# A change to a kernel

A Trainium2 kernel in Tile for eight cores. Each change is traced through the code before it is run; then its result is given, and at the end why.

## The inputs

From the reference program:

~~~python
D_MODEL = 1024
BATCH = 1
SEQ = 2048
DEPTH = 1
N_MEM = 256
RMS_EPS = 1e-6
RG_HEADS = 8
RG_HEAD_DIM = 64
RG_W = RG_HEADS * RG_HEAD_DIM
CONV_WIDTH = 4
LRU_C = 8.0
DA_HEADS = 4
DA_HEAD_DIM = 64
DA_V_DIM = 2 * DA_HEAD_DIM
DA_W = DA_HEADS * DA_V_DIM
LAYER_INDEX = 1
LAMBDA_INIT = 0.8 - 0.6 * math.exp(-0.3 * (LAYER_INDEX - 1))
Q_BLOCK = 128
XA_HEADS = 4
XA_HEAD_DIM = 128
XA_W = XA_HEADS * XA_HEAD_DIM
D_MIX = RG_W + DA_W + XA_W
IN_SPLITS = [RG_W, RG_W,
             DA_HEADS * 2 * DA_HEAD_DIM, DA_HEADS * 2 * DA_HEAD_DIM,
             DA_W, DA_W,
             XA_W, XA_W]
D_IN = sum(IN_SPLITS)
kernel_name = "hymba_style_rglru_diffattn_memxattn_layer"
_first_inputs = setup_float32
_narrow_inputs = setup_float32
~~~

The reference program's inputs, by name, type and shape, before any split over the cores:

~~~text
x: bfloat16 [1, 2048, 1024]
mem: bfloat16 [1, 256, 1024]
g_pre: bfloat16 [1024]
g_mem: bfloat16 [1024]
w_in: bfloat16 [1024, 4096]
w_mem_kv: bfloat16 [1024, 1024]
conv_w: bfloat16 [4, 512]
conv_b: bfloat16 [512]
w_rg_a: bfloat16 [8, 64, 64]
b_rg_a: bfloat16 [512]
w_rg_x: bfloat16 [8, 64, 64]
b_rg_x: bfloat16 [512]
lru_lambda: bfloat16 [512]
lambda_q1: bfloat16 [64]
lambda_k1: bfloat16 [64]
lambda_q2: bfloat16 [64]
lambda_k2: bfloat16 [64]
g_subln: bfloat16 [128]
w_out: bfloat16 [1536, 1024]
g_post: bfloat16 [1024]
~~~

## The kernel

This version passes the check below.

~~~python
import math
import ml_dtypes
import numpy as np
from concourse import bass, mybir
from concourse.replica_groups import get_cc_xor_peer_info
F32 = mybir.dt.float32
BF = mybir.dt.bfloat16
I32 = mybir.dt.int32
AF = mybir.ActivationFunctionType
OP = mybir.AluOpType
AX = mybir.AxisListType
ET = mybir.EngineType
POOL = ET.Pool
LAMBDA_INIT = 0.8 - 0.6 * math.exp(-0.3 * 0)
EPS = 1e-6
RGX, RGG, DQ, DK, DV, DG, XQ, XG = range(8)
SAFE_PROD = (8.0 * 60.0) ** 2
NEG = -1e30
def input_shard_spec():
    return {}
def kernel(tc, ins, outs):
    from contextlib import ExitStack
    nc = tc.nc
    out = outs[0]
    x, mem = ins["x"], ins["mem"]
    sp, act, dve, pe, pool = nc.sync, nc.scalar, nc.vector, nc.tensor, nc.gpsimd
    pid = nc.partition_id()
    h = pid // 2
    j = pid % 2
    ident_np = np.eye(128, dtype=np.float32)
    tri_np = np.triu(np.ones((128, 128), dtype=np.float32))
    neg_np = (1.0 - np.tril(np.ones((128, 128), dtype=np.float32))) * NEG
    cbf = nc.inline_tensor(np.concatenate([ident_np, tri_np, neg_np], axis=1).astype(ml_dtypes.bfloat16), name="cbf_tab")
    jt = np.zeros((8, 128, 4), dtype=np.float32)
    for r in range(8):
        jt[r, :, 0] = r % 2
        jt[r, :, 1] = 1 - r % 2
        jt[r, :, 2] = (1 - r % 2) * NEG
    jtab = nc.inline_tensor(jt, name="j_tab")
    with ExitStack() as es:
        big = es.enter_context(tc.sbuf_pool(name="big", bufs=1))
        wk = es.enter_context(tc.sbuf_pool(name="wk", bufs=2))
        def T(shape, dt, name):
            return big.tile(shape, dt, name=name)
        k_par = [T([128, 1024], BF, f"k_par{m}") for m in range(2)]
        v_par = T([128, 8, 130], BF, "v_par")
        tail_par = T([128, 8, 4], BF, "tail_par")
        carr = T([128, 2, 16], F32, "carr")
        kmax = T([128, 2, 2], F32, "kmax")
        yRA = T([128, 2, 4, 2, 128], BF, "yRA")
        yRD = [T([128, 4, 128], BF, f"yRD{c}") for c in range(2)]
        G = [T([128, 8, 1024], BF, f"G{c}") for c in range(2)]
        consts = T([128, 384], BF, "consts")
        ident, tri, negm = consts[:, 0:128], consts[:, 128:256], consts[:, 256:384]
        jv = T([128, 4], F32, "jv")
        w = T([128, 8, 8, 128], BF, "w")
        wkv = T([128, 8, 2, 128], BF, "wkv")
        wo = T([128, 12, 1024], BF, "wo")
        prow_g = T([16, 128], BF, "prow_g")
        prow = T([16, 128], BF, "prow")
        lamr = T([128, 4, 64], BF, "lamr")
        wga = T([128, 128], BF, "wga")
        wgx = T([128, 128], BF, "wgx")
        gpost = T([128, 1024], BF, "gpost")
        xres = T([128, 2, 1024], BF, "xres")
        early_cm = tc.sbuf_pool(name="early", bufs=1)
        early = early_cm.__enter__()
        xn = early.tile([128, 8, 1024], BF, name="xn")
        memn = T([128, 2, 1024], BF, "memn")
        xv = x[0].rearrange("(i j p) d -> p j i d", j=2, p=128)
        wv = ins["w_in"].rearrange("(k p) (g h f) -> p k h g f", p=128, g=8, h=4)
        def load_x(q):
            sp.dma_start(out=xn[:, 2 * q : 2 * q + 2, :], in_=xv[:, bass.ds(j, 1), 2 * q : 2 * q + 2, :].rearrange("p a i d -> p (a i) d"))
        def load_w(g):
            sp.dma_start(out=w[:, :, g, :], in_=wv[:, :, bass.ds(h, 1), g, :].rearrange("p k a f -> p k (a f)"))
        act.dma_start(out=consts[:], in_=cbf[:, :])
        act.dma_start(out=prow_g[0:8, :], in_=ins["g_pre"].rearrange("(k p) -> k p", p=128))
        act.dma_start(out=prow_g[8:16, :], in_=ins["g_mem"].rearrange("(k p) -> k p", p=128))
        wkvv = ins["w_mem_kv"].rearrange("(k p) (g h f) -> p k h g f", p=128, g=2, h=4)
        load_x(0)
        load_x(1)
        load_x(2)
        load_w(RGX)
        load_x(3)
        for g in (DK, DV, DQ):
            load_w(g)
        sp.dma_start(out=memn[:], in_=mem[0].rearrange("(b p) d -> p b d", p=128))
        for g in range(2):
            sp.dma_start(out=wkv[:, :, g, :], in_=wkvv[:, :, bass.ds(h, 1), g, :].rearrange("p k a f -> p k (a f)"))
        for g in (XQ, RGG, DG, XG):
            load_w(g)
        wov = ins["w_out"].rearrange("(k p) d -> p k d", p=128)
        xr = x[0].rearrange("(c h j p) d -> p c h j d", c=2, h=4, j=2)
        xr4 = x[0].rearrange("(t a j b p) d -> t p a j b d", t=4, a=2, j=2, b=2)
        def load_wo(k):
            pool.memset(wo[0:1, k, 0:1], 0.0)
            sp.dma_start(out=wo[:, k : k + 2, :], in_=wov[:, k : k + 2, :])
        def load_post():
            pool.memset(gpost[0:1, 0:1], 0.0)
            sp.dma_start(out=gpost[:], in_=ins["g_post"].rearrange("(a f) -> a f", a=1).broadcast_to([128, 1024]))
            sp.dma_start(out=xres[:, 0, :], in_=xr[:, 0, bass.ds(h, 1), bass.ds(j, 1), :].rearrange("p a b d -> p (a b d)"))
            for t in (2, 3):
                src = xr4[t, :, bass.ds(pid // 4, 1), bass.ds(j, 1), bass.ds(h % 2, 1), :].rearrange("p a j b d -> p (a j b d)")
                sp.dma_start(out=xres[64 * t - 128 : 64 * t - 64, 1, :], in_=src)
        pool.dma_start(out=jv[:], in_=jtab[bass.ds(pid, 1), :, :].rearrange("a p f -> (a p) f"))
        pool.memset(prow[:], 0.0)
        pool.dma_start(out=prow[0:4, :], in_=ins["conv_w"][:, bass.ds(h * 128, 128)])
        for n, nm in enumerate(["conv_b", "b_rg_a", "b_rg_x", "lru_lambda"]):
            pool.dma_start(out=prow[4 + n : 5 + n, :], in_=ins[nm].rearrange("(a f) -> a f", a=1)[:, bass.ds(h * 128, 128)])
        pool.dma_start(out=prow[8:9, :], in_=ins["g_subln"].rearrange("(a f) -> a f", a=1))
        pool.memset(wga[:], 0.0)
        pool.memset(wgx[:], 0.0)
        for t, nm in ((wga, "w_rg_a"), (wgx, "w_rg_x")):
            for e in range(2):
                pool.dma_start(out=t[64 * e : 64 * e + 64, 64 * e : 64 * e + 64], in_=ins[nm][bass.ds(h * 2 + e, 1), :, :].rearrange("a p f -> (a p) f"))
        for n, nm in enumerate(["lambda_q1", "lambda_k1", "lambda_q2", "lambda_k2"]):
            pool.dma_start(out=lamr[:, n, :], in_=ins[nm].rearrange("(a f) -> a f", a=1).broadcast_to([128, 64]))
        eps_c = T([128, 1], F32, "eps_c")
        dve.memset(eps_c[:], EPS)
        c16 = T([128, 1], F32, "c16")
        dve.memset(c16[:], 0.0625)
        ind = T([128, 4], BF, "ind")
        dve.memset(ind[:], 0.0)
        dve.memset(ind[0:64, 0:1], 1.0)
        dve.memset(ind[64:128, 1:2], 1.0)
        dve.memset(ind[:, 2:3], 0.5 ** 0.5)
        ones3 = T([3, 1], BF, "ones3")
        dve.memset(ones3[:], 1.0)
        psS = es.enter_context(tc.psum_pool(name="psS", bufs=4))
        psO = es.enter_context(tc.psum_pool(name="psO", bufs=1))
        slots = {"n": 0, "all": True}
        def stile(dt=F32, n=512):
            slots["n"] += 1
            if slots["all"] and slots["n"] % 2:
                return psO.tile([128, n], dt, name="s_ps", tag=f"o{slots['n'] // 2 % 4}")
            return psS.tile([128, n], dt, name="s_ps", tag="s")
        hnT = T([128, 8, 1024], BF, "hnT")
        memT = T([128, 8, 256], BF, "memT")
        k_own = [T([128, 1024], BF, f"k_own{m}") for m in range(2)]
        v_own = T([128, 8, 130], BF, "v_own")
        tail_own = T([128, 8, 4], BF, "tail_own")
        qz = [T([128, 1024], BF, f"qz{m}") for m in range(2)]
        xqT = T([128, 1024], BF, "xqT")
        kmT = T([128, 256], BF, "kmT")
        vm = T([128, 2, 130], BF, "vm")
        sg = {g: T([128, 1024], BF, f"sg{g}") for g in (RGG, DG, XG)}
        rgx = T([128, 8, 132], BF, "rgx")
        yA = T([128, 2, 4, 2, 128], BF, "yA")
        yD = [T([128, 4, 128], BF, f"yD{c}") for c in range(2)]
        pool.memset(v_own[:, :, 128:130], 1.0)
        pool.memset(vm[:, :, 128:130], 1.0)
        for m in range(2):
            oh = slice(64 - 64 * m, 128 - 64 * m)
            for t in (k_own[m], k_par[m]):
                pool.memset(t[oh, :], 0.0)
                pool.memset(t[64 - 64 * m : 65 - 64 * m, :], 1.0)
        ss = T([128, 16], F32, "ss")
        rst = T([128, 16], F32, "rst")
        pG = T([128, 16], F32, "pG")
        gpre, gmem = pG[:, 0:8], pG[:, 8:16]
        def blk(t, b0, n, f=128):
            return t.rearrange("p (b f) -> p b f", f=f)[:, b0 : b0 + n, :]
        def rsqrt_mean(o, s, n):
            act.activation(o, s, AF.Ln, scale=1.0 / n, bias=eps_c[:])
            act.activation(o, o, AF.Exp, scale=-0.5)
        def norm_stats(src, blks, base, late=False):
            hb = []
            for n, b in enumerate(blks):
                sq = wk.tile([128, 1024], BF, name="sqk", tag="sqk")
                col = ss[:, base + b : base + b + 1]
                if n % 2 and not late:
                    dve.scalar_tensor_tensor(sq[:], src[:, b, :], 1.0, src[:, b, :], OP.mult, OP.mult, accum_out=col)
                else:
                    act.activation(sq[:], src[:, b, :], AF.Square, accum_out=col)
                if n % 2:
                    rsqrt_mean(rst[:, base + b - 1 : base + b + 1], ss[:, base + b - 1 : base + b + 1], 1024)
                    for bb in (b - 1, b):
                        t = src[:, bb, :] if late else early.tile([128, 1024], BF, name="hn", tag="hn", bufs=4)
                        dve.tensor_scalar(t if late else t[:], src[:, bb, :], rst[:, base + bb : base + bb + 1], None, OP.mult)
                        hb.append(t)
            return hb
        def norm_tr(hb, dstT, g, col0, late=False):
            W = len(hb) * 128
            for dk in range(8):
                ps = stile(BF, 1024)
                for b, t in enumerate(hb):
                    pe.transpose(ps[:, b * 128 : b * 128 + 128], t[:, dk * 128 : dk * 128 + 128], ident)
                o = dstT[:, dk, col0 : col0 + W]
                if dk % 2 and not late:
                    act.activation(o, ps[:, 0:W], AF.Copy, scale=g[:, dk : dk + 1])
                else:
                    dve.tensor_scalar(o, ps[:, 0:W], g[:, dk : dk + 1], None, OP.mult)
        def projT(g, hf):
            ps = stile()
            for dk in range(8):
                pe.matmul(ps[:], w[:, dk, g, :], hnT[:, dk, hf * 512 : hf * 512 + 512], start=dk == 0, stop=dk == 7)
            return ps
        def gate_half(g, hf, ps=None):
            ps = ps or projT(g, hf)
            th = wk.tile([128, 512], BF, name="th", tag="th")
            act.activation(th[:], ps[:], AF.Tanh, scale=0.5)
            dve.scalar_tensor_tensor(sg[g][:, hf * 512 : hf * 512 + 512], th[:], 1.0, ps[:], OP.add, OP.mult)
        def gate(g):
            for hf in range(2):
                gate_half(g, hf)
        def proj_k(hf):
            cs = slice(hf * 512, hf * 512 + 512)
            ps = projT(DK, hf)
            act.copy(k_own[0][0:64, cs], ps[0:64, :])
            dve.tensor_copy(k_own[1][64:128, cs], ps[64:128, :])
        def proj_v(hf):
            ps = stile()
            for b in range(4):
                for dk in range(8):
                    pe.matmul(ps[:, b * 128 : b * 128 + 128], hnT[:, dk, (4 * hf + b) * 128 : (4 * hf + b) * 128 + 128], w[:, dk, DV, :], start=dk == 0, stop=dk == 7)
            dve.tensor_copy(v_own[:, 4 * hf : 4 * hf + 4, 0:128], blk(ps[:], 0, 4))
        def proj_x(hf):
            ps = projT(RGX, hf)
            act.copy(rgx[:, 4 * hf : 4 * hf + 4, 4:132], blk(ps[:], 0, 4))
            act.copy(tail_own[:, 4 * hf : 4 * hf + 4, :], blk(ps[:], 0, 4)[:, :, 124:128])
        es.enter_context(tc.manual_schedule())
        act.preload_act_table_set("natural_log_exp_and_others")
        pps = stile(BF, 1024)
        pe.transpose(pps[:, 0:16], prow_g[:], ident[0:16, 0:16])
        dve.tensor_copy(pG[:], pps[:, 0:16])
        hb = norm_stats(xn, (0, 1, 2, 3), 0)
        norm_tr(hb, hnT, gpre, 0)
        hb = norm_stats(xn, (4, 5, 6, 7), 0)
        proj_x(0)
        proj_k(0)
        norm_tr(hb, hnT, gpre, 512)
        early_cm.__exit__(None, None, None)
        rgp = es.enter_context(tc.sbuf_pool(name="rgp", bufs=1, reuse_waits="tile"))
        def R(shape, dt, name):
            return rgp.tile(shape, dt, name=name)
        proj_x(1)
        with tc.collective(
            replica_groups=[list(range(8))],
            shared_outs=[k_par[0][:], k_par[1][:], v_par[:], tail_par[:], carr[:], kmax[:], yRA[:], yRD[0][:], yRD[1][:], G[0][:], G[1][:]],
            sems=11,
        ) as cc:
            s_t, s_kv, s_c, s_a, s_y0, s_y1, s_y2, s_g0, s_g1, s_g2, s_g3 = cc.sems
            s_y = (s_y0, s_y1, s_y2)
            def arms():
                for arm in tc.SwitchCoreId([POOL], n=256):
                    def peer(x, arm=arm):
                        p = get_cc_xor_peer_info(arm.logical, x, node_id_4=arm.node_id_4)
                        return p, bin(p.peer_dma_mask).count("1")
                    yield arm, arm.logical % 8, peer
            def send(p, dst, src, sem):
                cc.remote_dma(dst, src, remote_sem=sem, pid=p.peer_pid, routing_id=p.peer_routing_id, dma_engine_mask=p.peer_dma_mask)
            for arm, me, peer in arms():
                p, n = peer(1)
                send(p, tail_par[:], tail_own[:], s_t)
                cc.wait_inc(s_t, n, acquire=[tail_par[:]])
            for m in range(2):
                pool.memset(qz[m][64 - 64 * m : 128 - 64 * m, :], 0.0)
            pT = T([128, 16], F32, "pT")
            pps = stile(BF, 1024)
            pe.transpose(pps[:, 0:16], prow[:], ident[0:16, 0:16])
            dve.tensor_copy(pT[:], pps[:, 0:16])
            cw = pT[:, 0:4]
            cb, ba, bx, lrl, gsub = (pT[:, 4 + n : 5 + n] for n in range(5))
            drv = T([128, 8], F32, "drv")
            ba2, bx2, m4sp, m512sp, gs4, lamn, m8sp = (drv[:, n : n + 1] for n in range(7))
            dve.tensor_scalar(ba2, ba, 0.5, None, OP.mult)
            dve.tensor_scalar(bx2, bx, 0.5, None, OP.mult)
            sp1 = T([128, 4], F32, "sp1")
            dve.tensor_scalar(sp1[:, 2:3], lrl, -1.0, 0.0, OP.mult, OP.max)
            dve.scalar_tensor_tensor(sp1[:, 0:1], sp1[:, 2:3], 2.0, lrl, OP.mult, OP.add)
            act.activation(sp1[:, 1:2], sp1[:, 0:1], AF.Exp, scale=-1.0)
            act.activation(sp1[:, 1:2], sp1[:, 1:2], AF.Ln, bias=1.0)
            dve.tensor_add(sp1[:, 3:4], sp1[:, 1:2], sp1[:, 2:3])
            dve.tensor_scalar(m4sp, sp1[:, 3:4], -4.0, None, OP.mult)
            dve.tensor_scalar(m8sp, sp1[:, 3:4], -8.0, None, OP.mult)
            dve.tensor_scalar(m512sp, sp1[:, 3:4], -512.0, None, OP.mult)
            dve.tensor_scalar(gs4, gsub, 0.5 * (1.0 - LAMBDA_INIT), None, OP.mult)
            lp = T([128, 2, 64], F32, "lp")
            ls = T([128, 2], F32, "ls")
            for n in range(2):
                dve.tensor_mul(lp[:, n, :], lamr[:, 2 * n, :], lamr[:, 2 * n + 1, :])
            dve.tensor_reduce(ls[:], lp[:], AX.X, OP.add)
            act.activation(ls[:], ls[:], AF.Exp)
            dve.tensor_sub(lamn, ls[:, 1:2], ls[:, 0:1])
            dve.tensor_scalar(lamn, lamn, -LAMBDA_INIT, None, OP.add)
            proj_k(1)
            tps = T([128, 9, 4], BF, "tps")
            dve.memset(tps[:, 0, :], 0.0)
            dve.tensor_copy(tps[:, 1:9, :], tail_par[:])
            hal = T([128, 8, 4], F32, "hal")
            dve.tensor_scalar(hal[:], tps[:, 0:8, :], jv[:, 1:2], None, OP.mult)
            dve.scalar_tensor_tensor(rgx[:, :, 0:4], tps[:, 1:9, :], jv[:, 0:1], hal[:], OP.mult, OP.add)
            xc = R([128, 8, 128], F32, "xc")
            xcb = R([128, 1024], BF, "xcb")
            dve.tensor_scalar(xc[:], rgx[:, :, 4:132], cw[:, 3:4], cb, OP.mult, OP.add)
            for k in (2, 1, 0):
                o = xc[:] if k else blk(xcb[:], 0, 8)
                dve.scalar_tensor_tensor(o, rgx[:, :, 1 + k : 129 + k], cw[:, k : k + 1], xc[:], OP.mult, OP.add)
            bq = T([128, 8], F32, "bq")
            nk = T([128, 8], F32, "nk")
            def norms2(pair, col):
                sk = wk.tile([128, 1024], BF, name="sqk", tag="sqk")
                for m in range(2):
                    hr = slice(64 * m, 64 * m + 64)
                    pool.tensor_mul(sk[hr, :], pair[m][hr, :], pair[m][hr, :])
                def mm():
                    ps = stile()
                    for b in range(8):
                        pe.matmul(ps[:, 2 * b : 2 * b + 2], sk[:, b * 128 : b * 128 + 128], ind[:, 0:2], start=True, stop=True)
                    dve.tensor_reduce(col, ps[:, 0:16].rearrange("p (b m) -> p m b", m=2), AX.X, OP.max)
                return mm
            def norms1(src, n, col):
                sk = wk.tile([128, 1024], BF, name="sqk", tag="sqk")
                pool.tensor_mul(sk[:, 0 : 128 * n], src, src)
                def mm():
                    ps = stile()
                    for b in range(n):
                        pe.matmul(ps[:, b : b + 1], sk[:, b * 128 : b * 128 + 128], ind[:, 2:3], start=True, stop=True)
                    dve.tensor_reduce(col, ps[:, 0:n], AX.X, OP.max)
                return mm
            mm_k = norms2(k_own, kmax[:, 0, :])
            hb = norm_stats(memn, (0, 1), 8, True)
            proj_v(0)
            proj_v(1)
            def proj_q(hf):
                ps = projT(DQ, hf)
                act.copy(qz[0][0:64, hf * 512 : hf * 512 + 512], ps[0:64, :])
                dve.tensor_copy(qz[1][64:128, hf * 512 : hf * 512 + 512], ps[64:128, :])
            proj_q(0)
            mm_k()
            load_wo(0)
            for arm, me, peer in arms():
                p, n = peer(1)
                for m in range(2):
                    hr = slice(64 * m, 64 * m + 64)
                    send(p, k_par[m][hr, :], k_own[m][hr, :], s_kv)
                send(p, v_par[:], v_own[:], s_kv)
                send(p, kmax[:, 1, :], kmax[:, 0, :], s_kv)
            proj_q(1)
            mm_q = norms2(qz, bq[:, 0:2])
            load_wo(2)
            cown = T([128, 16], F32, "cown")
            def rg_gate(wg, b2, th):
                for hf in range(2):
                    ps = stile()
                    pe.matmul(ps[:], wg[:], xcb[:, hf * 512 : hf * 512 + 512], start=True, stop=True)
                    act.activation(th[:, hf * 512 : hf * 512 + 512], ps[:], AF.Tanh, scale=0.5, bias=b2)
            thr = R([128, 1024], F32, "thr")
            thi = R([128, 1024], BF, "thi")
            a = R([128, 8, 128], F32, "a")
            a2 = R([128, 1024], F32, "a2")
            u = R([128, 8, 128], F32, "u")
            hs = xc[:].rearrange("p b f -> p (b f)")
            af, uf = a[:].rearrange("p b f -> p (b f)"), u[:].rearrange("p b f -> p (b f)")
            rg_gate(wga, ba2, thr)
            rg_gate(wgx, bx2, thi)
            dve.scalar_tensor_tensor(uf, thi[:], 1.0, xcb[:], OP.add, OP.mult)
            act.activation(a2[:], thr[:], AF.Exp, scale=m8sp, bias=m8sp)
            act.preload_act_table_set("natural_log_exp_and_others")
            dve.tensor_scalar(a2[:], a2[:], 1.0 - 2.0 ** -24, None, OP.min)
            act.activation(a2[:], a2[:], AF.Ln, scale=-0.0625, bias=c16[:])
            act.activation(a2[:], a2[:], AF.Exp, scale=0.5)
            act.activation(af, thr[:], AF.Exp, scale=m4sp, bias=m4sp)
            dve.tensor_reduce(cown[:, 0:8], blk(thr[:], 0, 8), AX.X, OP.add)
            act.activation(cown[:, 0:8], cown[:, 0:8], AF.Exp, scale=m4sp, bias=m512sp)
            for hf in range(2):
                ps = projT(XQ, hf)
                dve.tensor_copy(xqT[:, hf * 512 : hf * 512 + 512], ps[:])
            mm_x = norms1(xqT[:], 8, bq[:, 2:3])
            mm_q()
            norm_tr(hb, memT, gmem, 0, True)
            ps = stile()
            for dk in range(8):
                pe.matmul(ps[:, 0:256], wkv[:, dk, 0, :], memT[:, dk, :], start=dk == 0, stop=dk == 7)
            act.copy(kmT[:], ps[:, 0:256])
            ps = stile()
            for b in range(2):
                for dk in range(8):
                    pe.matmul(ps[:, b * 128 : b * 128 + 128], memT[:, dk, b * 128 : b * 128 + 128], wkv[:, dk, 1, :], start=dk == 0, stop=dk == 7)
            act.copy(vm[:, :, 0:128], blk(ps[:], 0, 2))
            mm_m = norms1(kmT[:], 2, nk[:, 2:3])
            for arm, me, peer in arms():
                cc.wait_inc(s_kv, 4 * peer(1)[1], acquire=[k_par[0][:], k_par[1][:], v_par[:], kmax[:, 1, :]])
            kx = T([3, 4], F32, "kx")
            kok = T([3, 1], BF, "kok")
            flag = T([1, 1], I32, "flag")
            def flag_maxima():
                dve.tensor_max(nk[:, 0:2], kmax[:, 0, :], kmax[:, 1, :])
                kqb = T([128, 2, 32], BF, "kqb")
                dve.memset(kqb[:], 0.0)
                dve.tensor_copy(kqb[:, 0, 0:3], nk[:, 0:3])
                dve.tensor_copy(kqb[:, 1, 0:3], bq[:, 0:3])
                tp = stile(BF, 1024)
                for n in range(2):
                    pe.transpose(tp[0:32, n * 128 : n * 128 + 128], kqb[:, n, :], ident)
                return tp
            def flag_check(tp):
                dve.tensor_reduce(kx[:, 0:2], tp[0:3, 0:256].rearrange("p (n f) -> p n f", f=128), AX.X, OP.max)
                dve.tensor_mul(kx[:, 2:3], kx[:, 0:1], kx[:, 1:2])
                dve.tensor_scalar(kok[:], kx[:, 2:3], SAFE_PROD, None, OP.is_lt)
                ps = stile()
                pe.matmul(ps[0:1, 0:1], ones3[:], kok[:], start=True, stop=True)
                act.copy(flag[:], ps[0:1, 0:1])
            def yA_parts(c, t):
                if c == 0:
                    return [(yA[:, 0, :, t, :], 0, 4, 128)]
                return [(yA[:, 1, :, t, 64 * e : 64 * e + 64], 8 + 4 * e, 4, 64) for e in range(2)]
            def rg_carry():
                cseq = T([128, 2, 8, 2], F32, "cseq")
                for k in range(2):
                    dve.tensor_copy(cseq[:, k, :, :], carr[:, :, 8 * k : 8 * k + 8].rearrange("p j b -> p b j"))
                cst = T([128, 18], F32, "cst")
                dve.memset(cst[:, 0:1], 0.0)
                dve.tensor_tensor_scan(cst[:, 1:17], cseq[:, 0, :, :].rearrange("p b j -> p (b j)"), cseq[:, 1, :, :].rearrange("p b j -> p (b j)"), 0.0, OP.mult, OP.add)
                cin = T([128, 8, 1], F32, "cin")
                cs2 = cst[:].rearrange("p (b j) -> p b j", j=2)
                dve.tensor_scalar(cin[:], cs2[:, 0:8, 0:1], jv[:, 1:2], None, OP.mult)
                dve.scalar_tensor_tensor(cin[:], cs2[:, 0:8, 1:2], jv[:, 0:1], cin[:], OP.mult, OP.add)
                dve.tensor_mul(cin[:], cin[:], a0[:])
                dve.tensor_add(u[:, :, 0:1], u[:, :, 0:1], cin[:])
            def rg_finish():
                dve.tensor_tensor_scan(hs, af, uf, 0.0, OP.mult, OP.add)
            def rg_gated():
                for o, lo, n, f in yA_parts(0, 0) + yA_parts(1, 0):
                    pool.tensor_mul(o, blk(hs, lo, n, f), blk(sg[RGG][:], lo, n, f))
            XS = 128.0 ** -0.5
            PX = [[T([128, 512], BF, f"PX{c}{m}") for m in range(2)] for c in range(2)]
            def xattn_parts(c):
                P = PX[c]
                ox = wk.tile([128, 4, 128], BF, name="ox", tag="ox")
                def probs():
                    for m in range(2):
                        ps = stile()
                        pe.matmul(ps[:], kmT[:, m * 128 : m * 128 + 128], xqT[:, c * 512 : c * 512 + 512], start=True, stop=True)
                        act.activation(P[m][:], ps[:], AF.Exp, scale=XS)
                def probs_safe():
                    for q in range(4):
                        ps = stile()
                        pe.matmul(ps[:, 0:256], xqT[:, c * 512 + q * 128 : c * 512 + q * 128 + 128], kmT[:], start=True, stop=True)
                        mx = wk.tile([128, 1], F32, name="mx", tag="mx")
                        dve.tensor_reduce(mx[:], ps[:, 0:256], AX.X, OP.max)
                        dve.tensor_scalar(mx[:], mx[:], -XS, None, OP.mult)
                        pq = wk.tile([128, 256], BF, name="pq", tag="pq")
                        act.activation(pq[:], ps[:, 0:256], AF.Exp, scale=XS, bias=mx[:])
                        pt = stile(BF, 1024)
                        for m in range(2):
                            pe.transpose(pt[:, m * 128 : m * 128 + 128], pq[:, m * 128 : m * 128 + 128], ident)
                        for m in range(2):
                            dve.tensor_copy(P[m][:, q * 128 : q * 128 + 128], pt[:, m * 128 : m * 128 + 128])
                def weighted():
                    for qq in range(2):
                        o = stile()
                        for q in range(2):
                            for m in range(2):
                                pe.matmul(o[:, q * 129 : q * 129 + 129], P[m][:, (2 * qq + q) * 128 : (2 * qq + q) * 128 + 128], vm[:, m, 0:129], start=m == 0, stop=m == 1)
                        rx = wk.tile([128, 2], F32, name="rx", tag="rx")
                        dve.reciprocal(rx[:], o[:, 0:258].rearrange("p (q f) -> p q f", f=129)[:, :, 128])
                        o3 = o[:, 0:258].rearrange("p (q f) -> p q f", f=129)[:, :, 0:128]
                        dve.tensor_mul(ox[:, 2 * qq : 2 * qq + 2, :], o3, rx[:].unsqueeze(2).broadcast_to([128, 2, 128]))
                def gated():
                    tp = stile(BF, 1024)
                    for q in range(4):
                        pe.transpose(tp[:, q * 128 : q * 128 + 128], ox[:, q, :], ident)
                    for o, lo, n, f in yA_parts(c, 1):
                        dve.scalar_tensor_tensor(o, blk(tp[:], lo - c * (512 // f), n, f), 0.5, blk(sg[XG][:], lo, n, f), OP.mult, OP.mult)
                return probs, probs_safe, weighted, gated
            xa = [xattn_parts(c) for c in range(2)]
            mm_x()
            dve.tensor_mul(uf, uf, a2[:])
            mm_m()
            tp = flag_maxima()
            ps = projT(RGG, 0)
            flag_check(tp)
            a0 = T([128, 8, 1], F32, "a0")
            dve.tensor_copy(a0[:], a[:, :, 0:1])
            dve.memset(a[:, :, 0:1], 0.0)
            dve.tensor_tensor_scan(hs, af, uf, 0.0, OP.mult, OP.add)
            dve.tensor_copy(cown[:, 8:16], blk(hs, 0, 8)[:, :, 127])
            for arm, me, peer in arms():
                tot = 0
                for xx in (0, 1):
                    p, n = peer(xx)
                    send(p, carr[:, me % 2, :], cown[:], s_c)
                    tot += n
                cc.wait_inc(s_c, tot, acquire=[carr[:]])
            for k in (8, 10, 4, 6):
                load_wo(k)
            load_post()
            gate_half(RGG, 0, ps)
            gate_half(RGG, 1)
            xa[0][0]()
            xa[1][0]()
            fv = nc.values_load(flag[:], engines=[ET.PE, ET.Activation, ET.DVE], min_val=0, max_val=3)
            with tc.If(fv < 3):
                for c in range(2):
                    xa[c][1]()
                for m in range(2):
                    row = 64 - 64 * m
                    zt = wk.tile([128, 1024], BF, name="zt", tag="sqk")
                    dve.memset(zt[:], 0.0)
                    for b in range(8):
                        mx4 = wk.tile([128, 8], F32, name="mx4", tag="mx4")
                        dve.memset(mx4[:], NEG)
                        for s, kk in ((0, k_own[m]), (1, k_par[m])):
                            for g0 in range(0, b + 1, 4):
                                nb = min(4, b + 1 - g0)
                                ps = stile()
                                pe.matmul(ps[:, 0 : nb * 128], qz[m][:, b * 128 : b * 128 + 128], kk[:, g0 * 128 : (g0 + nb) * 128], start=True, stop=True)
                                full = nb if g0 + nb <= b else nb - 1
                                slot = 4 * s + 2 * (g0 // 4)
                                if full:
                                    dve.tensor_reduce(mx4[:, slot : slot + 1], ps[:, 0 : full * 128], AX.X, OP.max)
                                if full < nb:
                                    dg = wk.tile([128, 128], F32, name="dg", tag="dg")
                                    pd = ps[:, full * 128 : full * 128 + 128]
                                    if s == 0:
                                        dve.tensor_add(dg[:], pd, negm)
                                    else:
                                        dve.tensor_scalar(dg[:], pd, jv[:, 2:3], None, OP.add)
                                    dve.tensor_reduce(mx4[:, slot + 1 : slot + 2], dg[:], AX.X, OP.max)
                        mm = wk.tile([128, 1], F32, name="mm", tag="mm")
                        dve.tensor_reduce(mm[:], mx4[:], AX.X, OP.max)
                        dve.tensor_scalar(zt[:, b * 128 + row : b * 128 + row + 1], mm[:], -1.0, None, OP.mult)
                    tp = stile(BF, 1024)
                    for b in range(8):
                        pe.transpose(tp[:, b * 128 : b * 128 + 128], zt[:, b * 128 : b * 128 + 128], ident)
                    dve.tensor_copy(qz[m][row : row + 1, :], tp[row : row + 1, :])
            slots["all"] = False
            oT = blk(thr[:], 0, 8)
            ob = blk(xcb[:], 0, 8)
            s1 = T([128, 16], F32, "s1")
            def combine(q, O):
                last = q >= 6
                r = wk.tile([128, 2], F32, name="r", tag="r")
                t = wk.tile([128, 128], F32, name="t", tag="t")
                osq = wk.tile([128, 128], F32, name="osq", tag="osq")
                o = oT[:, q, :]
                dve.reciprocal(r[:], O[:, 0:258].rearrange("p (q f) -> p q f", f=129)[:, :, 128])
                if last:
                    act.activation(t[:], O[:, 0:128], AF.Copy, scale=r[:, 0:1])
                else:
                    dve.tensor_scalar(t[:], O[:, 0:128], r[:, 0:1], None, OP.mult)
                dve.tensor_scalar(r[:, 1:2], r[:, 1:2], lamn, None, OP.mult)
                dve.scalar_tensor_tensor(o, O[:, 129:257], r[:, 1:2], t[:], OP.mult, OP.add)
                if last:
                    act.activation(osq[:], o, AF.Square, accum_out=s1[:, q : q + 1])
                else:
                    dve.scalar_tensor_tensor(osq[:], o, 1.0, o, OP.mult, OP.mult, accum_out=s1[:, q : q + 1])
            def norm(q0, n):
                rsqrt_mean(s1[:, 8 + q0 : 8 + q0 + n], s1[:, q0 : q0 + n], 128)
                for q in range(q0, q0 + n):
                    dve.tensor_scalar(ob[:, q, :], oT[:, q, :], s1[:, 8 + q : 9 + q], None, OP.mult)
            def gated(q0, n):
                tp = stile(BF, 1024)
                for q in range(n):
                    pe.transpose(tp[:, q * 128 : q * 128 + 128], ob[:, q0 + q, :], ident)
                dve.scalar_tensor_tensor(yD[q0 // 4][:, q0 % 4 : q0 % 4 + n, :], blk(tp[:], 0, n), gs4, blk(sg[DG][:], q0, n), OP.mult, OP.mult)
            def scores(t, i, s):
                off = max(i - 2 * t, 0) * 128
                W = 256 - off
                kk = k_own if s == 0 else k_par
                P = wk.tile([128, 512], BF, name="P1", tag="P1", bufs=8)
                S = stile()
                for m in range(2):
                    pe.matmul(S[:, m * W : m * W + W], kk[m][:, i * 128 : i * 128 + 128], qz[m][:, t * 256 + off : t * 256 + 256], start=True, stop=True)
                act.activation(P[:, 0 : 2 * W], S[:, 0 : 2 * W], AF.Exp, scale=0.125)
                if i >= 2 * t:
                    d = P[:, 0 : 2 * W].rearrange("p (m w) -> p m w", m=2)[:, :, 0:128]
                    if s == 0:
                        (pool if t < 2 else dve).tensor_mul(d, d, tri.unsqueeze(1).broadcast_to([128, 2, 128]))
                    else:
                        (pool if t < 2 else dve).tensor_scalar(d, d, jv[:, 0:1], None, OP.mult)
                return P
            def values(t, O, i, s, P):
                v = v_own if s == 0 else v_par
                q0 = max(i - 2 * t, 0)
                W = 256 - 128 * q0
                for q in range(q0, 2):
                    for m in range(2):
                        lo = m * W + (q - q0) * 128
                        pe.matmul(O[q][:, m * 129 : m * 129 + 129], P[:, lo : lo + 128], v[:, i, 0:129], start=i == 0 and s == 0 and m == 0, stop=i == 2 * t + q and s == 1, skip_group_check=True)
            AHEAD = 6
            NORM_LAG, GATE_LAG = 3, 6
            def dattn(extra, after):
                units = [(t, i, s) for t in range(4) for i in range(2 * t + 2) for s in (0, 1)]
                events = [(at, n, f) for n, (at, f) in enumerate(extra)]
                Ps, Os = {}, {}
                total = len(units) + AHEAD
                for n in range(total):
                    if n < len(units):
                        Ps[n] = scores(*units[n])
                    for _, _, f in sorted((e for e in events if e[0] == n), key=lambda e: e[1]):
                        f()
                    p = n - AHEAD
                    if p >= 0:
                        t, i, s = units[p]
                        if t not in Os:
                            Os[t] = [psO.tile([128, 512], F32, name=f"o{q}", tag=f"o{2 * (t % 2) + q}") for q in range(2)]
                        values(t, Os[t], i, s, Ps.pop(p))
                        if s == 1 and i >= 2 * t:
                            combine(i, Os[t][i - 2 * t])
                            if i % 2 and t:
                                q0, nq = ((0, 4), (4, 2), (6, 2))[t - 1]
                                events += [
                                    (n + NORM_LAG, len(events), lambda q0=q0, nq=nq: norm(q0, nq)),
                                    (n + GATE_LAG, len(events) + 1, lambda q0=q0, nq=nq: gated(q0, nq)),
                                    (n + GATE_LAG, len(events) + 2, lambda t=t: after(t)),
                                ]
                for _, _, f in sorted((e for e in events if e[0] >= total), key=lambda e: (e[0], e[1])):
                    f()
            def exchange_A():
                for arm, me, peer in arms():
                    for c in range(2):
                        for hx in range(4):
                            p, n = peer(2 * hx)
                            send(p, yRA[:, c, me // 2, :, :], yA[:, c, (me // 2) ^ hx, :, :], s_a)
                    cc.wait_inc(s_a, 2 * sum(peer(2 * hx)[1] for hx in range(4)), acquire=[yRA[:]])
            def exchange(k):
                for arm, me, peer in arms():
                    for hx in range(4):
                        p, n = peer(2 * hx)
                        hh = (me // 2) ^ hx
                        if k == 0:
                            send(p, yRD[0][:, me // 2, :], yD[0][:, hh, :], s_y[0])
                        else:
                            e = k - 1
                            send(p, yRD[1][:, me // 2, 64 * e : 64 * e + 64], yD[1][:, 2 * e + hh // 2, 64 * (hh % 2) : 64 * (hh % 2) + 64], s_y[k])
            def received(k, peer):
                dst = yRD[0][:] if k == 0 else yRD[1][:, :, 64 * k - 64 : 64 * k]
                cc.wait_inc(s_y[k], sum(peer(2 * hx)[1] for hx in range(4)), acquire=[dst])
            def outproj_A(c, hf, ps, types=(0, 1)):
                for t in types:
                    for hh in range(4):
                        pe.matmul(ps[:], yRA[:, c, hh, t, :], wo[:, 8 * t + hh, hf * 512 : hf * 512 + 512], start=t + hh == 0, stop=False, skip_group_check=True)
            def outproj_D(k, hf, ps):
                pr = RANGES[k]
                for hh in range(4):
                    pe.matmul(ps[pr, :], yRD[min(k, 1)][:, hh, pr], wo[:, 4 + hh, hf * 512 : hf * 512 + 512], start=False, stop=hh == 3, skip_group_check=True)
            RANGES = (slice(0, 128), slice(0, 64), slice(64, 128))
            t1s = [wk.tile([128, 1024], BF, name="t1", tag="sqk") for _ in range(2)]
            ov0 = out[0].rearrange("(c r p) d -> c p r d", c=2, r=8)
            ov1 = out[0].rearrange("(t r p) d -> t p r d", t=4, r=8)
            class Finish:
                def __init__(self, k):
                    self.k, self.c, self.pr = k, min(k, 1), RANGES[k]
                    self.sy = wk.tile([128, 4], F32, name="sy", tag="sy", bufs=3)
                    self.t1 = t1s[self.c]
                    self.y = [None, None]
                def square(self, hf, ps):
                    sq = wk.tile([128, 512], BF, name="sq", tag="sq")
                    y = wk.tile([128, 512], F32, name="yg", tag="yg")
                    act.activation(sq[self.pr, :], ps[self.pr, :], AF.Square, accum_out=self.sy[self.pr, hf : hf + 1])
                    if hf:
                        self.total()
                    dve.tensor_mul(y[self.pr, :], ps[self.pr, :], gpost[self.pr, hf * 512 : hf * 512 + 512])
                    self.y[hf] = y
                def total(self):
                    sy = self.sy[self.pr, :]
                    dve.tensor_add(sy[:, 2:3], sy[:, 0:1], sy[:, 1:2])
                def scale(self):
                    sy = self.sy[self.pr, :]
                    act.activation(sy[:, 3:4], sy[:, 2:3], AF.Ln, scale=1.0 / 1024, bias=eps_c[self.pr, :])
                    act.activation(sy[:, 3:4], sy[:, 3:4], AF.Exp, scale=-0.5)
                def emit(self, hf):
                    pr, t1 = self.pr, self.t1
                    cs = slice(hf * 512, hf * 512 + 512)
                    dve.scalar_tensor_tensor(t1[pr, cs], self.y[hf][pr, :], self.sy[pr, 3:4], xres[pr, self.c, cs], OP.mult, OP.add)
                def gather(self, p, me, hf, sem):
                    cs = slice(hf * 512, hf * 512 + 512)
                    slot = me if self.k == 0 else me // 4 * 4 + me % 2 * 2 + me // 2 % 2
                    send(p, G[self.c][self.pr, slot, cs], self.t1[self.pr, cs], sem)
                def gathered(self, peer, me, hfs, sem):
                    if me == 0:
                        cs = slice(hfs[0] * 512, hfs[-1] * 512 + 512)
                        cc.wait_inc(sem, len(hfs) * sum(peer(xx)[1] for xx in range(8)), acquire=[G[self.c][self.pr, :, cs]])
                def store(self, cols, ranks=slice(0, 8), eng=sp):
                    src = G[self.c][self.pr, ranks, cols]
                    dst = ov1[self.k + 1] if self.k else ov0[0]
                    eng.dma_start(out=dst[:, ranks, cols], in_=src, cond=pid == 0)
            f = [Finish(k) for k in range(3)]
            cur = {}
            extra = []
            def burst0(hf, part):
                if part == 0:
                    cur[hf] = stile()
                if part < 2:
                    outproj_A(0, hf, cur[hf], (part,))
                else:
                    outproj_D(0, hf, cur[hf])
                    f[0].square(hf, cur[hf])
            def send0():
                for arm, me, peer in arms():
                    p, n = peer(me)
                    for hf in range(2):
                        f[0].gather(p, me, hf, s_g0)
                    received(1, peer)
                    f[0].gathered(peer, me, (0, 1), s_g0)
                f[0].store(slice(0, 1024), slice(0, 4))
            def send1():
                for arm, me, peer in arms():
                    p, n = peer(me)
                    for hf in range(2):
                        f[1].gather(p, me, hf, s_g1)
            tok = T([1, 64], F32, "tok")
            tok2 = T([1, 64], F32, "tok2")
            def after(t):
                exchange(t - 1)
                if t == 1:
                    for arm, me, peer in arms():
                        received(0, peer)
            extra += [
                (0, lambda: gate_half(XG, 0)),
                (1, xa[0][2]),
                (2, lambda: gate_half(XG, 1)),
                (3, xa[1][2]),
                (4, lambda: gate_half(DG, 0)),
                (6, lambda: gate_half(DG, 1)),
                (6, lambda: act.preload_act_table_set("natural_log_exp_and_others")),
                (7, rg_carry),
                (8, rg_finish),
                (9, xa[0][3]),
                (11, xa[1][3]),
                (12, rg_gated),
                (12, exchange_A),
            ]
            for hf in range(2):
                for part in range(3):
                    extra.append((26 + 3 * hf + part, lambda hf=hf, part=part: burst0(hf, part)))
            extra += [(33, f[0].scale), (34, lambda: f[0].emit(0)), (35, lambda: f[0].emit(1)), (36, send0)]
            pp = [None, None]
            def tail_A(hf):
                pp[hf] = psO.tile([128, 512], F32, name="pp", tag=f"o{hf}")
                outproj_A(1, hf, pp[hf])
            extra.append((47, lambda: tail_A(0)))
            dattn(extra, after)
            pool.memset(tok[:], 0.0)
            sp.dma_start(out=tok2[:], in_=tok[:])
            f[0].store(slice(0, 1024), slice(4, 8))
            tail_A(1)
            for hf in range(2):
                outproj_D(1, hf, pp[hf])
                f[1].square(hf, pp[hf])
            f[1].scale()
            f[1].emit(0)
            f[1].emit(1)
            for arm, me, peer in arms():
                received(2, peer)
            send1()
            for hf in range(2):
                outproj_D(2, hf, pp[hf])
                f[2].square(hf, pp[hf])
            f[2].scale()
            for arm, me, peer in arms():
                f[1].gathered(peer, me, (0, 1), s_g1)
            f[1].store(slice(0, 1024))
            for hf, sem in ((0, s_g2), (1, s_g3)):
                f[2].emit(hf)
                for arm, me, peer in arms():
                    p, n = peer(me)
                    f[2].gather(p, me, hf, sem)
                    f[2].gathered(peer, me, (hf,), sem)
                f[2].store(slice(hf * 512, hf * 512 + 512))
~~~

## The check

Each version is built for the chip and then run in the instruction-level simulator with its race detector on. The run must end, and the outputs must be finite and agree with the reference within bounds. A version can fail by a data race, a semaphore race, a deadlock, NaN or inf, wrong values, a read of memory that it has not written, or a refusal by the build. The simulator fills memory that was never written with NaN and refuses most reads of bytes that still belong to an earlier tile. Tile gives a tile its slot at its first write; tiles of one tag take their slots in the order in which the code first writes them, while other ready work may be reordered; a deadlock over slots is found when the kernel is built.

## Change 1, to the kernel above

~~~diff
--- before.py
+++ after.py
@@ -354,20 +354,20 @@
             af, uf = a[:].rearrange("p b f -> p (b f)"), u[:].rearrange("p b f -> p (b f)")
             rg_gate(wga, ba2, thr)
             rg_gate(wgx, bx2, thi)
+            act.activation(a2[:], thr[:], AF.Exp, scale=m8sp, bias=m8sp)
             dve.scalar_tensor_tensor(uf, thi[:], 1.0, xcb[:], OP.add, OP.mult)
-            act.activation(a2[:], thr[:], AF.Exp, scale=m8sp, bias=m8sp)
+            dve.tensor_reduce(cown[:, 0:8], blk(thr[:], 0, 8), AX.X, OP.add)
+            dve.tensor_scalar(a2[:], a2[:], 1.0 - 2.0 ** -24, None, OP.min)
+            gate(RGG)
             act.preload_act_table_set("natural_log_exp_and_others")
-            dve.tensor_scalar(a2[:], a2[:], 1.0 - 2.0 ** -24, None, OP.min)
             act.activation(a2[:], a2[:], AF.Ln, scale=-0.0625, bias=c16[:])
             act.activation(a2[:], a2[:], AF.Exp, scale=0.5)
             act.activation(af, thr[:], AF.Exp, scale=m4sp, bias=m4sp)
-            dve.tensor_reduce(cown[:, 0:8], blk(thr[:], 0, 8), AX.X, OP.add)
             act.activation(cown[:, 0:8], cown[:, 0:8], AF.Exp, scale=m4sp, bias=m512sp)
             for hf in range(2):
                 ps = projT(XQ, hf)
                 dve.tensor_copy(xqT[:, hf * 512 : hf * 512 + 512], ps[:])
             mm_x = norms1(xqT[:], 8, bq[:, 2:3])
-            mm_q()
             norm_tr(hb, memT, gmem, 0, True)
             ps = stile()
             for dk in range(8):
@@ -405,6 +405,7 @@
                 if c == 0:
                     return [(yA[:, 0, :, t, :], 0, 4, 128)]
                 return [(yA[:, 1, :, t, 64 * e : 64 * e + 64], 8 + 4 * e, 4, 64) for e in range(2)]
+            a0 = T([128, 8, 1], F32, "a0")
             def rg_carry():
                 cseq = T([128, 2, 8, 2], F32, "cseq")
                 for k in range(2):
@@ -465,31 +466,32 @@
                         dve.scalar_tensor_tensor(o, blk(tp[:], lo - c * (512 // f), n, f), 0.5, blk(sg[XG][:], lo, n, f), OP.mult, OP.mult)
                 return probs, probs_safe, weighted, gated
             xa = [xattn_parts(c) for c in range(2)]
+            mm_q()
             mm_x()
-            dve.tensor_mul(uf, uf, a2[:])
             mm_m()
             tp = flag_maxima()
-            ps = projT(RGG, 0)
-            flag_check(tp)
-            a0 = T([128, 8, 1], F32, "a0")
-            dve.tensor_copy(a0[:], a[:, :, 0:1])
-            dve.memset(a[:, :, 0:1], 0.0)
-            dve.tensor_tensor_scan(hs, af, uf, 0.0, OP.mult, OP.add)
-            dve.tensor_copy(cown[:, 8:16], blk(hs, 0, 8)[:, :, 127])
-            for arm, me, peer in arms():
-                tot = 0
-                for xx in (0, 1):
-                    p, n = peer(xx)
-                    send(p, carr[:, me % 2, :], cown[:], s_c)
-                    tot += n
-                cc.wait_inc(s_c, tot, acquire=[carr[:]])
-            for k in (8, 10, 4, 6):
-                load_wo(k)
-            load_post()
-            gate_half(RGG, 0, ps)
-            gate_half(RGG, 1)
+            dve.tensor_mul(uf, uf, a2[:])
             xa[0][0]()
             xa[1][0]()
+            flag_check(tp)
+            slots["n"] += slots["n"] % 2
+            xg0 = projT(XG, 0)
+            slots["all"] = False
+            def rg_local():
+                dve.tensor_copy(a0[:], a[:, :, 0:1])
+                dve.memset(a[:, :, 0:1], 0.0)
+                dve.tensor_tensor_scan(hs, af, uf, 0.0, OP.mult, OP.add)
+                dve.tensor_copy(cown[:, 8:16], blk(hs, 0, 8)[:, :, 127])
+                for arm, me, peer in arms():
+                    tot = 0
+                    for xx in (0, 1):
+                        p, n = peer(xx)
+                        send(p, carr[:, me % 2, :], cown[:], s_c)
+                        tot += n
+                    cc.wait_inc(s_c, tot, acquire=[carr[:]])
+                for k in (8, 10, 4, 6):
+                    load_wo(k)
+                load_post()
             fv = nc.values_load(flag[:], engines=[ET.PE, ET.Activation, ET.DVE], min_val=0, max_val=3)
             with tc.If(fv < 3):
                 for c in range(2):
@@ -525,7 +527,6 @@
                     for b in range(8):
                         pe.transpose(tp[:, b * 128 : b * 128 + 128], zt[:, b * 128 : b * 128 + 128], ident)
                     dve.tensor_copy(qz[m][row : row + 1, :], tp[row : row + 1, :])
-            slots["all"] = False
             oT = blk(thr[:], 0, 8)
             ob = blk(xcb[:], 0, 8)
             s1 = T([128, 16], F32, "s1")
@@ -567,9 +568,9 @@
                 if i >= 2 * t:
                     d = P[:, 0 : 2 * W].rearrange("p (m w) -> p m w", m=2)[:, :, 0:128]
                     if s == 0:
-                        (pool if t < 2 else dve).tensor_mul(d, d, tri.unsqueeze(1).broadcast_to([128, 2, 128]))
+                        (pool if t == 1 else dve).tensor_mul(d, d, tri.unsqueeze(1).broadcast_to([128, 2, 128]))
                     else:
-                        (pool if t < 2 else dve).tensor_scalar(d, d, jv[:, 0:1], None, OP.mult)
+                        (pool if t == 1 else dve).tensor_scalar(d, d, jv[:, 0:1], None, OP.mult)
                 return P
             def values(t, O, i, s, P):
                 v = v_own if s == 0 else v_par
@@ -709,17 +710,18 @@
                     for arm, me, peer in arms():
                         received(0, peer)
             extra += [
-                (0, lambda: gate_half(XG, 0)),
+                (0, lambda: gate_half(XG, 0, xg0)),
+                (0, rg_local),
                 (1, xa[0][2]),
                 (2, lambda: gate_half(XG, 1)),
                 (3, xa[1][2]),
                 (4, lambda: gate_half(DG, 0)),
                 (6, lambda: gate_half(DG, 1)),
                 (6, lambda: act.preload_act_table_set("natural_log_exp_and_others")),
-                (7, rg_carry),
+                (7, xa[0][3]),
+                (8, rg_carry),
                 (8, rg_finish),
-                (9, xa[0][3]),
-                (11, xa[1][3]),
+                (9, xa[1][3]),
                 (12, rg_gated),
                 (12, exchange_A),
             ]
~~~

### Trace

1. The hunks in order, without judgement.
   - RG block: the a2 Exp moves above the uf product. The thr reduction moves up. `gate(RGG)` goes in before the table preload, and `mm_q()` leaves (tag "sqk", `bq`, one PSUM tile).
   - `a0` (128x8 F32, pool big) is created earlier.
   - Flag block: `mm_q()` now stands before `mm_x()`. The uf·a2 product and both probs move, and `flag_check` comes after the probs. `slots["n"]` is rounded to even, `xg0 = projT(XG, 0)` is held, and `slots["all"]` becomes False. The local scan, carry send, s_c wait and wo loads become `rg_local`.
   - The later `slots["all"] = False` goes.
   - Masks for t == 0 move from pool to dve.
   - Event list: XG half 0 uses `xg0`, `rg_local` runs at 0, the gated parts move to 7 and 9, and `rg_carry` moves to 8.

2. RG block values. `act.activation(a2[:], thr[:], AF.Exp...)` reads the finished thr. uf reads thi and xcb. Neither touches the other's bytes, so the swap is harmless. The reduction writes `cown[:, 0:8]` from thr, and the ACT Exp over `cown[:, 0:8]` still follows it. `gate(RGG)` reads hnT and w[:, :, RGG, :], both written earlier, and writes sg[RGG], which is first read by `rg_gated` at event 12. Its two "th" tiles fit bufs=2. This closes.

3. Activation tables. Tanh now runs between the a2 Exp and the Ln, and the preload of `natural_log_exp_and_others` comes after the Tanh. The XG and DG gates at events 0 to 6 still precede the preload at event 6. This closes on that event line.

4. `mm_q` and tag "sqk". `wk = ...sbuf_pool(name="wk", bufs=2)` gives "sqk" two slots. First writes around here, in code order:
   - sk_k, written by pool in `mm_k = norms2(k_own, ...)`.
   - sq0 and sq1 of `norm_stats(memn, ...)`, each dead after its own ACT Square.
   - `mm_k()` reads sk_k, so both slots are then free.
   - sk_q, from `mm_q = norms2(qz, bq[:, 0:2])`: one live.
   - sk_x, from `mm_x = norms1(xqT[:], 8, ...)`: two live.
   - sk_m, from `mm_m = norms1(kmT[:], 2, ...)`.

   Before the change `mm_q()` stood between sk_x and sk_m. Its eight matmuls were the last readers of sk_q, so sk_m took that slot. After it, sk_q, sk_x and sk_m are all first written before any reader of the three is traced. That is three live tiles for two slots.

5. Can the third first write get a slot? `pool.tensor_mul(sk[:, 0 : 128 * n], src, src)` for sk_m needs the release of sk_q or sk_x. The readers are in `mm_q()` and `mm_x()`, both later in the code. Between them stands the pool core switch with `cc.wait_inc(s_kv, 4 * peer(1)[1], ...)`.
   On the queues alone there is an escape. PE reaches mm_q after the memT transposes and the kmT and vm matmuls, none of which waits for sk_m, so PE could free sk_q while pool waits.
   The program sits under `tc.manual_schedule()`, however, so the written order is the schedule. In that order the write of sk_m comes before the release it waits for, and a switch block lies between. Taking mm_q ahead would require the builder to move PE work over the blocked write and over that block. The printed lines do not show how manual_schedule treats this.

6. Does the passing code rely on such overtaking anywhere?
   - P1: AHEAD = 6 makes seven tiles live of bufs=8.
   - "yg": f[1] emits both halves before f[2] squares, so two of two.
   - "hn": four tiles, all read by `norm_tr` before the next `norm_stats`... except that correction is needed here: the second `norm_stats` follows `norm_tr(hb, hnT, gpre, 0)`, so those reads do precede it.
   - "o{q}": t and t+2 share a tag, and combine of t comes first.

   All of these release in written order. Only the new sk_m does not.

7. PSUM tiles. flag_maxima's `tp` stays live over four probs tiles and is read in `flag_check`. One kind of tile recurs after eight calls, so the fifth call does not claim its bank. After `slots["n"] += slots["n"] % 2` the counter is even, so xg0 takes an odd count and a psO tag. The If block then uses only psS with four slots, one or two live. xg0 is read at event 0, while psO "o0" to "o3" are next written at n = 6. This closes on `p = n - AHEAD`.

8. `rg_local`. It runs at event 0 on every core. Each core sends cown to itself and its peer before waiting on s_c, so no cross-core cycle forms. a0 is copied before `a[:, :, 0:1]` is cleared, and `rg_carry` at 8 reads carr, which the wait acquires. uf is already multiplied by a2. thr becomes `oT` only at combine, n >= 6, after its last reader. wo rows 8, 10, 4 and 6 are loaded here and first used at event 26. These close.

9. Masks and gated parts. For t == 0 dve multiplies bf16 P by tri or jv, which is legal as it already is for t >= 2, and it keeps these off a pool that may sit at s_c. For t == 1 the masks come at n = 8 to 11 on pool, after the wait. `xa[0][3]` at 7 follows weighted at 1 and sg[XG] at 0 and 2. `xa[1][3]` at 9 follows weighted at 3. `exchange_A` at 12 follows `rg_gated` in list order. These close.

10. Weighing. The value changes, PSUM tags, carry exchange and masks hold. The one fault is three live "sqk" tiles over two slots, with the freeing reads written after the third first write and beyond a core switch. If the schedule keeps the written order, the build meets this first as a slot deadlock. If PE work may overtake, the version runs correctly. The forecast is a deadlock over "sqk", with real room for a pass.

Verdict before the run: it deadlocks (chance of passing: 42 in 100).

### Result

The version passed the check.

## Why change 1 passed

A near version deadlocked:

~~~text
concourse.bass_interp.DeadlockException: Deadlock detected!
Tile s_ps_2627 (needed by I-2583, BassTileConditionalBlock from kernel.py::494) is waiting for a slot of tag 'o3' of pool 'psO' (bufs=1); all of that tag's slots are held by s_ps_2562.
If the tiles on a line above must be live at the same time, raise bufs= for their tag or give some of them another tag.
Core 0, ins I-3026, InstMatmult from kernel.py::565 deadlocked waiting for instruction I-2847, InstTensorCopy from kernel.py::527 to complete in instruction I-3026
Core 0, ins I-3026, InstMatmult from kernel.py::565 deadlocked waiting for instruction I-2583, BassTileConditionalBlock from kernel.py::494 to start in instruction I-3026
[cut]
~~~

From that version to this one:

~~~diff
--- before.py
+++ after.py
@@ -475,5 +475,7 @@
             xa[1][0]()
             flag_check(tp)
+            slots["n"] += slots["n"] % 2
             xg0 = projT(XG, 0)
+            slots["all"] = False
             def rg_local():
                 dve.tensor_copy(a0[:], a[:, :, 0:1])
@@ -526,5 +528,4 @@
                         pe.transpose(tp[:, b * 128 : b * 128 + 128], zt[:, b * 128 : b * 128 + 128], ident)
                     dve.tensor_copy(qz[m][row : row + 1, :], tp[row : row + 1, :])
-            slots["all"] = False
             oT = blk(thr[:], 0, 8)
             ob = blk(xcb[:], 0, 8)
~~~

The place that could most easily break is `xg0 = projT(XG, 0)`. Its PSUM tile is written before `tc.If(fv < 3)` and first read after it, by `gate_half(XG, 0, xg0)` at event 0. The preceding `stile()` calls number 54, so xg0 is the 55th: odd, tag `o` 55 // 2 % 4 = `o3`, with `bufs=1`.

`slots["all"] = False`, now ahead of the If, sends every `stile()` inside the block to psS with four slots. Each of those tiles is released inside the block, and dattn first claims `o3` at n = 10, after the gate.

In the near version that line stood after the If. Calls 57, 59, 61 and 63 then took `o0` to `o3`. The message names this: `s_ps_2627`, needed by the `BassTileConditionalBlock`, waits for `o3`, held by `s_ps_2562`, which by the count is xg0. The block could not start, and the matmul at I-3026 waited on the block. The rule is from the message plus Tile's account that an If is scheduled as one discrete unit. That the gate is not moved ahead of the block is likely, from the message.

The added rounding line changes nothing here, since 54 is even. The "sqk" order also holds, because PE work that is ready may overtake the blocked Pool write.

On a chip. No chip run of this version is shown, and a pass in the simulator leaves that open.

The trace in hindsight. Step 5 went wrong. It assumed that under `tc.manual_schedule()` the written order fixes the releases, so that `pool.tensor_mul(sk[:, 0 : 128 * n], src, src)` for sk_m could never get a slot. The stated rule orders first writes of one tag, and `tc.manual_schedule()` keeps the written order only per engine; the scheduler still chooses how the engines interleave. The matmuls of `mm_q()` read sk_q and `ind`, need nothing from sk_m, and stand in no block, so they can free the slot. Step 5 wrote down this escape and then weighed against it.

It also treated `cc.wait_inc(s_kv, ...)` as an obstacle. By default that call holds no engine; users of its acquired buffers wait, and mm_q uses none. Steps 8 and 9 repeat the error for s_c.

Step 7 reached the real risk and closed it rightly, without saying that the moved `slots["all"] = False` was what closed it. One number is off: `o2` and `o3` are next claimed at n = 10, not n = 6. Step 8 has another, which does no harm: `burst0` first uses `wo` rows 8 to 11 at event 27 and rows 4 to 7 at event 28, not at 26.

To carry over. When a PSUM tile is filled before a Tile `If` and read after it, count which tag it takes and check that no allocation inside the block asks for that tag, unless the tag has slots to spare. For extra live tiles of a tag outside any block, check whether the freeing reads depend on the blocked write, not only where they are written.
